# A change to a kernel

A Trainium2 kernel in raw Bass. Each change is traced through the code before it is run; then its result is given, and at the end why.

## The inputs

From the reference program:

~~~python
D_MODEL = 1024
BATCH = 1
SEQ = 512
DEPTH = 2
DEC_BATCH = 8
DEC_SEQ = 8
PAST_LEN = 4096
PAGE_SIZE = 128
N_MIXERS = 2
N_HEADS = 4
DK = D_MODEL // 8
DV = D_MODEL // 4
QK_W = N_HEADS * DK
V_W = N_HEADS * DV
CONV_W = 4
GATE_RANK = 16
GLA_NORMALIZER = 16.0
D_FF = ((8 * D_MODEL // 3 + 255) // 256) * 256
MLSTM_CHUNK = 64
GLA_CHUNK = 32
N_MLSTM = (DEPTH + 1) // 2
N_GLA = DEPTH // 2
EPS = 1e-6
kernel_name = 'hybrid_mlstm_gla_macaron_step'
_drawn_inputs = setup_inputs
def setup_inputs(seed: int = 0) -> dict:
    key = jax.random.key(seed)
    ks = jax.random.split(key, 24)
    nrm = lambda k, shape, s: jax.random.normal(k, shape, jnp.float32) * s
    mlstm_in_w = 2 * QK_W + 2 * V_W + 2 * N_HEADS
    gla_in_w = 2 * QK_W + 2 * V_W + GATE_RANK
    f_bias = jnp.linspace(3.0, 6.0, N_HEADS, dtype=jnp.float32)[None, :] + nrm(ks[15], (N_MLSTM, N_HEADS), 0.01)
    return {
        'x_prompt': nrm(ks[0], (BATCH, SEQ, D_MODEL), 1.0),
        'x_sample': nrm(ks[1], (DEC_BATCH, DEC_SEQ, D_MODEL), 1.0),
        'state_mlstm_C': nrm(ks[2], (N_MLSTM, DEC_BATCH, N_HEADS, DK, DV), 0.5),
        'state_mlstm_n': nrm(ks[3], (N_MLSTM, DEC_BATCH, N_HEADS, DK), 0.5),
        'state_mlstm_m': nrm(ks[4], (N_MLSTM, DEC_BATCH, N_HEADS), 0.5),
        'state_mlstm_conv': nrm(ks[5], (N_MLSTM, DEC_BATCH, CONV_W - 1, 2 * QK_W), 1.0),
        'state_gla_S': nrm(ks[6], (N_GLA, DEC_BATCH, N_HEADS, DK, DV), 0.5),
        'norm_w': 1.0 + nrm(ks[7], (DEPTH, 3, D_MODEL), 0.02),
        'final_norm_w': 1.0 + nrm(ks[8], (D_MODEL,), 0.02),
        'ffn_w_gate': nrm(ks[9], (DEPTH, 2, D_MODEL, D_FF), D_MODEL ** -0.5),
        'ffn_w_up': nrm(ks[10], (DEPTH, 2, D_MODEL, D_FF), D_MODEL ** -0.5),
        'ffn_w_down': nrm(ks[11], (DEPTH, 2, D_FF, D_MODEL), D_FF ** -0.5),
        'mlstm_w_in': nrm(ks[12], (N_MLSTM, D_MODEL, mlstm_in_w), D_MODEL ** -0.5),
        'mlstm_conv_w': nrm(ks[13], (N_MLSTM, CONV_W, 2 * QK_W), CONV_W ** -0.5),
        'mlstm_conv_b': nrm(ks[14], (N_MLSTM, 2 * QK_W), 0.01),
        'mlstm_b_i': nrm(ks[16], (N_MLSTM, N_HEADS), 0.1),
        'mlstm_b_f': f_bias,
        'mlstm_hnorm_w': 1.0 + nrm(ks[17], (N_MLSTM, V_W), 0.02),
        'mlstm_w_out': nrm(ks[18], (N_MLSTM, V_W, D_MODEL), V_W ** -0.5),
        'gla_w_in': nrm(ks[19], (N_GLA, D_MODEL, gla_in_w), D_MODEL ** -0.5),
        'gla_w_a2': nrm(ks[20], (N_GLA, GATE_RANK, QK_W), GATE_RANK ** -0.5),
        'gla_b_a': nrm(ks[21], (N_GLA, QK_W), 0.01),
        'gla_hnorm_w': 1.0 + nrm(ks[22], (N_GLA, V_W), 0.02),
        'gla_w_out': nrm(ks[23], (N_GLA, V_W, D_MODEL), V_W ** -0.5),
    }
def setup_inputs(seed=0):
    import zlib
    import numpy as np
    out = dict(_drawn_inputs(seed))
    spreads = {}
    factors = {'final_norm_w': 2.995, 'mlstm_hnorm_w': 3.27, 'gla_b_a': 8.0, 'gla_hnorm_w': 6.328}
    for name, (base, spread) in spreads.items():
        noise = np.random.default_rng([zlib.crc32(name.encode()), seed]).standard_normal(out[name].shape)
        drawn = base * np.exp(spread * noise) if base else spread * noise
        out[name] = __import__('jax').numpy.asarray(drawn.astype(out[name].dtype))
    for name, factor in factors.items():
        out[name] = (out[name] * factor).astype(out[name].dtype)
    return out
~~~

## The kernel

This version passes the check below. Parts that the changes do not touch are left out, as marked.

~~~python
import concourse.bass as bass
from concourse import mybir
from contextlib import ExitStack
import numpy as np
D_MODEL = 1024
SEQ, DEC_BATCH, DEC_SEQ = 512, 8, 8
N_HEADS, DK, DV = 4, 128, 256
CONV_W = 4
GATE_RANK = 16
GLA_NORMALIZER = 16.0
D_FF = 2816
EPS = 1e-6
P = 128
SAMPLE = DEC_BATCH * DEC_SEQ
TOK = SAMPLE + SEQ
HALF_TOK = TOK // 2
KT_X = D_MODEL // P
GROUPS = ((0, 8), (8, 8), (16, 6))
N_CH = SEQ // P
TT = 1 + N_CH
# ... lines 21 to 26 left out
QK_SCALE = DK ** -0.5
D_MAX = 1e12
N_NORMS = 7
SSQ_LAST = 4 * (N_NORMS - 1)
PLAIN = (5, 1, 1, 1)
# ... lines 32 to 55 left out
PHASES, N_PAIRS = schedule()
# ... lines 57 to 59 left out
    ones = np.ones((P, P), np.float32)
# ... lines 61 to 73 left out
C_ID, C_ONE, C_CAUSAL, C_CAUSAL_S = 0, P, 2 * P, 3 * P
# ... lines 75 to 97 left out
def program(nc, io):
# ... lines 99 to 101 left out
    with ctx:
        def sb(name, shape, dt=f32):
            return ctx.enter_context(nc.sbuf_tensor(name, shape, dt))
        def sem(name):
            return ctx.enter_context(nc.semaphore(name))
# ... lines 107 to 109 left out
        raw = sb("raw", [P, 2, RAW_ALL])
        w_hi, w_lo = sb("w_hi", [P, 4, KT_X * P], f32r), sb("w_lo", [P, 4, KT_X * P], f32r)
        h_hi = inner.enter_context(nc.sbuf_tensor("h_hi", [P, 8, TOK], f32r))
        h_lo = inner.enter_context(nc.sbuf_tensor("h_lo", [P, 8, TOK], f32r))
# ... lines 114 to 120 left out
        rstd = sb("rstd", [P, TOK])
        rstd_eps = sb("rstd_eps", [P, TT + 1])
        rstd_tok, eps = rstd_eps[:, 0:TT], rstd_eps[:, TT:TT + 1]
        norm_w = sb("norm_w", [P, N_NORMS, KT_X])
        head_w = sb("head_w", [P, 2, KT_X])
        cst = sb("cst", [P, C_ALL])
        level_mask = sb("level_mask", [P, len(LEVELS) + 1, P], mybir.dt.uint8)
        conv_w = inner.enter_context(nc.sbuf_tensor("conv_w", [P, KT_X, CONV_W + 1], f32))
# ... lines 129 to 157 left out
        ps = ctx.enter_context(nc.psum_tensor("ps", [P, 8, 512], f32))
        neg_w = sb("neg_w", [P, 4, KT_X // 2])
        def raw_slot(slot, n=KT_X * P):
# ... lines 161 to 164 left out
        ident, ones = cst[:, C_ID:C_ID + P], cst[:, C_ONE:C_ONE + P]
# ... lines 166 to 171 left out
        def T(i):
            return scratch[:, i, :]
        def T2(i):
            return scratch[:, i:i + 2, :]
        def cut2(ap):
            return ap.rearrange("p (c n) -> p c n", c=2)
# ... lines 178 to 197 left out
        def y_hi_of(h):
            return h_lo[:, 2 * h:2 * h + 2, :]
        def y_lo_of(h):
            return h_hi[:, h:h + N_HEADS + 1:N_HEADS, :]
        def two(ap):
            return ap.rearrange("p (a n) -> p a n", a=2)
        def half_of(ap, c):
            return ap[..., c * HALF_TOK:(c + 1) * HALF_TOK]
# ... lines 206 to 228 left out
        FIRST, SECOND = slice(0, HALF_TOK), slice(HALF_TOK, TOK)
# ... lines 230 to 233 left out
        x_in = [sem(f"x_in{i}") for i in range(4)]
        norm_in, const_in, state_in, state_out, out_done = (sem(n) for n in (
            "norm_in", "const_in", "state_in", "state_out", "out_done"))
        hi_done, lo_done, pe_done, psum_free = (sem(n) for n in ("hi_done", "lo_done", "pe_done", "psum_free"))
        tg_ready, silu_done, h_ready, hh_done, hl_ready = (sem(n) for n in (
            "tg_ready", "silu_done", "h_ready", "hh_done", "hl_ready"))
        sum_ready, unit_hi, unit_lo, product_done, copy_done, part_ready, gate_done = (sem(n) for n in (
            "sum_ready", "unit_hi", "unit_lo", "product_done", "copy_done", "part_ready", "gate_done"))
        t_ready, t_hi_done, t_lo_done = (sem(n) for n in ("t_ready", "t_hi_done", "t_lo_done"))
# ... lines 243 to 250 stand in the diff
        gates_done, gates_copied, rz_ready, rz_exp, rexp_ready, rexp_done, cols_done, cols_ready = (
            sem(n) for n in ("gates_done", "gates_copied", "rz_ready", "rz_exp", "rexp_ready", "rexp_done",
                             "cols_done", "cols_ready"))
        rows_out, bc_in, scores_done, ktok_done, e_ready, e_exp, qw_ready, ktok_ready, att_ready = (
            sem(n) for n in ("rows_out", "bc_in", "scores_done", "ktok_done", "e_ready", "e_exp", "qw_ready",
                             "ktok_ready", "att_ready"))
        u_done, states_ready, qn_ready, num_done, den_abs, den_ready, den_sq, ht_ready = (sem(n) for n in (
            "u_done", "states_ready", "qn_ready", "num_done", "den_abs", "den_ready", "den_sq", "ht_ready"))
        hsq_done, hsum_done, hvar_ready, hr_ready, y_ready, y_hi, y_lo, state_ready = (sem(n) for n in (
# ... lines 260 to 269 left out
        fsum_done = sem("fsum_done")
        final_ready, dve_chain, act_chain = sem("final_ready"), sem("dve_chain"), sem("act_chain")
        N_CONST = len(io["small"]) - 1
        CONST_ALL = 16 * N_CONST
        block = ctx.enter_context(nc.Block())
        @block.sync
        def _(sp):
# ... lines 277 to 302 left out
            def state_load(mixer, h):
                src, u = io["state_c"] if mixer == 0 else io["state_g"], N_HEADS * mixer + h
# ... lines 305 to 410 left out
        def _(pe):
            def split_product(out, w_pair, x_pair, first, last):
                (wh, wl), (xh, xl) = w_pair, x_pair
                for j, (a, b) in enumerate(((wh, xh), (wh, xl), (wl, xh))):
                    for o, c in out:
                        ins = nc.tensor.matmul(o, a, b[:, c] if c is not None else b,
                                               start=first and j == 0, stop=last and j == 2)
                return ins
            def src_waits(ph):
# ... lines 420 to 429 stand in the diff
                return ins
            XN = (lambda k: xn_hi[:, k, :], lambda k: xn_lo[:, k, :])
            Y = (lambda k: h_lo[:, k, :], lambda k: h_hi[:, k // 2 + N_HEADS * (k % 2), :])
            def feature_pair(ph, i, half, by_bank=False, first_norm=False):
# ... lines 434 to 436 left out
                for blk in range(2):
                    slot = 2 * half + blk
                    pe.wait_ge(lo_done, 2 * pair + blk + 1)
                    for cs in ((0,), (1,)) if by_bank and blk == 1 else ((0, 1),):
                        for k in range(ph["k"]):
# ... lines 442 to 448 stand in the diff
                            at = weight_at(ph["kind"], blk, k)
                            ws = slice(at * P, (at + 1) * P)
                            ins = split_product(out, (w_hi[:, slot, ws], w_lo[:, slot, ws]),
                                                (xh[:, k, :], xl[:, k, :]), k == 0, k == ph["k"] - 1)
                return ins
            def seven_pair(ph, i, half):
# ... lines 455 to 466 left out
                def x_tiles(pick, c):
                    return lambda k: (half_of(pick(xn_hi, k), c), half_of(pick(xn_lo, k), c))
                def t_tiles(t):
# ... lines 470 to 479 stand in the diff
                pe.wait_ge(copy_done, 3 * w + 1)
# ... lines 481 to 491 left out
            def token_sums(norm):
                pe.wait_ge(ssq_done, 4 * (norm + 1))
                if norm == 0:
                    pe.wait_ge(const_in, CONST_ALL)
                for j in range(3):
                    ins = nc.tensor.matmul(ps[:, j, HALF_TOK:HALF_TOK + 192], ones, T(5)[:, 192 * j:192 * (j + 1)],
                                           start=True, stop=True)
# ... lines 499 to 508 stand in the diff
                def iteration(i, first_norm=False, bank_wait=True, by_bank=(), seven=()):
                    for half in range(2):
# ... lines 511 to 513 left out
                        if half in seven:
# ... lines 515 to 523 stand in the diff
                    iteration(2, seven=(1,))
                    iteration(3, seven=(0, 1))
                elif consumer:
                    iteration(0, first_norm=True, seven=(1,))
# ... lines 528 to 580 left out
            def mix_qk(ph):
# ... lines 582 to 587 left out
                for pp in range(4):
# ... lines 589 to 592 left out
                    if pp == 3 and mixer == 1:
# ... lines 594 to 599 stand in the diff
                            ins = feature_block(2 * half + blk, 4 * half + 2 * blk, (k, k + 1), XN, KT_X)
# ... lines 601 to 622 left out
            def o_part(ph, h, blk, kh, piece=None):
                mixer, idx = ph["mixer"], O_AT[ph["mixer"]][h]
                pair, slot = ph["base"] + idx, 2 * (idx % 2) + blk
# ... lines 626 to 802 left out
            def first_out(ph, sums, tails):
# ... lines 804 to 819 stand in the diff
                    n = N_LEV * (h // 2) + j
# ... lines 821 to 941 left out
            def mix_out(ph):
                for pp in range(1, 4):
                    pair, half = ph["base"] + pp, pp % 2
                    pe.wait_ge(psum_free, pair - 1)
                    if pp == 1:
# ... lines 947 to 953 stand in the diff
                def sums(c):
                    pe.wait_ge(ssq_done, SSQ_LAST + 4 * (c + 1))
                    nc.tensor.matmul(ps[:, 6 + c, 0:HALF_TOK], ones, half_of(T(5), c), start=True, stop=True)\
                        .then_inc(fsum_done, 1)
                def piece(j, ks):
                    c, pp, bank = j // 4, j % 4, 2 * (j % 3)
                    for blk in range(2):
                        slot = 2 * pp + blk
# ... lines 962 to 971 left out
                early, last = range(ph["k"] - 1), range(ph["k"] - 1, ph["k"])
# ... lines 973 to 998 left out
        def _(act):
            chain = [0]
            def own(ins):
                chain[0] += 1
                ins.then_inc(act_chain, 1)
                act.wait_ge(act_chain, chain[0])
            def split(ph, i, half, first=False):
                pair = ph["base"] + 2 * i + half
                if not first:
                    act.wait_ge(pe_done, pair - 1)
                for blk in range(2):
                    slot = 2 * half + blk
                    act.wait_ge(raw_full[slot], 8 * (pair - half) + 16)
                    nc.scalar.activation(w_hi[:, slot, :], raw_slot(slot), ACT.Copy).then_inc(hi_done, 1)
# ... lines 1013 to 1023 left out
            def weights_high(ph, i, half):
                pair = ph["base"] + 2 * i + half
                act.wait_ge(pe_done, pair - 1)
                act.wait_ge(raw_full[2 * half], 8 * (pair - half) + 16)
                nc.scalar.activation(w_hi[:, 2 * half, :], raw_w(half), ACT.Copy).then_inc(hi_done, 1)
# ... lines 1029 to 1071 left out
            def t_high(ph, pp):
                n = 8 * ph["ffn"] + 2 * pp
                act.wait_ge(t_ready, n + 1)
                nc.scalar.activation(xn_hi[:, 2 * pp:2 * pp + 2, :], T2(3), ACT.Copy).then_inc(t_hi_done, 1)
# ... lines 1076 to 1078 left out
            def xn_high(norm, m):
                nc.scalar.activation(xn_hi[:, m, :], x[:, m, :], ACT.Copy, scale=norm_w[:, norm, m:m + 1])\
                    .then_inc(xn_hi_done, 1)
            def squares(norm, pp):
                if pp >= 2:
# ... lines 1084 to 1098 stand in the diff
                q = ph["plain"] + m
                act.wait_ge(tg_ready, q + 1)
# ... lines 1101 to 1106 left out
            def u_even(ph, pp):
# ... lines 1108 to 1110 left out
                nc.scalar.activation(T(3 + pp % 2), x[:, 2 * pp, :], ACT.Copy,
                                     scale=norm_w[:, ph["norm"], 2 * pp:2 * pp + 1]).then_inc(even_ready, 1)
            def early_even(ph, pp):
# ... lines 1114 to 1116 left out
                nc.scalar.activation(T(2), x[:, 2 * pp, :], ACT.Copy,
                                     scale=norm_w[:, ph["norm"], 2 * pp:2 * pp + 1]).then_inc(even_ready, 1)
            def feeds(j):
                return j + 1 < len(PHASES) and PHASES[j + 1]["kind"] == "G" and PHASES[j + 1]["skip"] == 1
# ... lines 1121 to 1124 left out
            def g_phase(j, ph):
                n = ph["pairs"] // 2
                def seven_half(i, half, last=False):
                    seven_rest(j, ph, i, half, last)
                    seven_rows(ph, i, half, last)
                if ph["group"]:
                    seven_start(ph, 0, 0)
                    with act.Fori(0, n - 1) as i:
# ... lines 1133 to 1143 stand in the diff
                        seven_half(i, 0)
                        seven_half(i, 1)
                else:
                    split_next(j, 0, 0)
# ... lines 1148 to 1155 stand in the diff
                    split_next(j, 1, 0)
                    u_even(ph, 2)
# ... lines 1158 to 1197 left out
            def mlstm_conv(base):
                def first_tap(m):
# ... lines 1200 to 1206 left out
                    nc.scalar.activation(conv_out_at(m), buf[:, 0:CONV_OUT], ACT.Identity,
                                         bias=conv_w[:, w, CONV_W:CONV_W + 1], scale=conv_w[:, w, 0:1])\
# ... lines 1209 to 1218 left out
            def mlstm_qk(j, ph):
                R, base = slice(0, N_HEADS), ph["base"]
# ... lines 1221 to 1230 stand in the diff
                silu(0)
                split(ph, 1, 1)
# ... lines 1233 to 1236 left out
                nc.scalar.activation(T(3)[R], T(3)[R], ACT.Exp).then_inc(rexp_done, 1)
# ... lines 1238 to 1257 left out
            def prompt_squares(mixer, h):
                act.wait_ge(ht_ready, N_HEADS * mixer + h + 1)
                nc.scalar.activation(T2(5)[:, :, SAMPLE:TOK], ps[:, 4:6, :], ACT.Square).then_inc(hsq_done, 1)
            def high_values(mixer, h):
# ... lines 1262 to 1266 left out
                for r in (0, SAMPLE):
# ... lines 1268 to 1279 stand in the diff
                    split(ph, idx // 2, idx % 2)
                def exponentials(h):
# ... lines 1282 to 1284 left out
                    nc.scalar.activation(e[:, 0:SEQ], e[:, 0:SEQ], ACT.Exp).then_inc(e_exp, 1)
# ... lines 1286 to 1336 left out
                split_at(9)
# ... lines 1338 to 1343 stand in the diff
                    if h >= 2:
                        act.wait_ge(dsum_ready, h - 1)
                    for j, (a, b) in enumerate(PIECES):
                        nc.scalar.activation(dec(h)[:, a:b], ps[:, bank + j, 0:b - a], ACT.Abs, bias=b_a[:, h:h + 1])
                        ins = nc.scalar.activation(T(8 + h % 2)[:, a:b], ps[:, bank + j, 0:b - a], ACT.Relu,
                                                   bias=neg_b_a[:, h:h + 1], scale=-1.0)
# ... lines 1350 to 1354 left out
                for h in heads:
                    nc.scalar.activation(dec(h), dec(h), ACT.Ln, bias=1.0).then_inc(dln_done, 1)
            def decay_out(heads):
                for h in heads:
                    act.wait_ge(dsum_ready, h + 1)
                    nc.scalar.activation(dec(h), dec(h), ACT.Exp, scale=-1.0 / GLA_NORMALIZER).then_inc(dec_ready, 1)
            def gla_qk(j, ph):
                for pp in range(4):
# ... lines 1363 to 1369 stand in the diff
                        decay_out((0, 1))
# ... lines 1371 to 1413 left out
            def last_down(j, ph):
                base, n = ph["base"], ph["k"] * P
                def late_split(pp):
                    act.wait_ge(pe_done, base)
                    for blk in range(2):
                        slot = 2 * (pp % 2) + blk
                        act.wait_ge(raw_full[slot], 8 * (base + 2) + 16)
                        nc.scalar.activation(late_weights(xn_hi, pp, blk, n), raw_slot(slot, n), ACT.Copy)\
                            .then_inc(hi_done, 1)
                def half_squares(i):
                    c, pp = i // 4, i % 4
                    act.wait_ge(psum_free, base + i + 1)
                    if pp >= 2:
                        act.wait_ge(ssq_done, SSQ_LAST + 4 * c + pp - 1)
# ... lines 1428 to 1435 stand in the diff
                late_split(3)
# ... lines 1437 to 1466 left out
        def _(pool):
            G = nc.gpsimd
# ... lines 1469 to 1511 left out
        def _(dve):
            V = nc.vector
            chain = [0]
            def own(ins):
                chain[0] += 1
                ins.then_inc(dve_chain, 1)
                dve.wait_ge(dve_chain, chain[0])
            def split(ph, i, half, blocks=range(2)):
                pair = ph["base"] + 2 * i + half
                for blk in blocks:
                    slot = 2 * half + blk
                    dve.wait_ge(hi_done, 2 * pair + blk + 1)
                    V.tensor_tensor(w_lo[:, slot, :], raw_slot(slot), w_hi[:, slot, :].bitcast(f32),
                                    ALU.subtract).then_inc(lo_done, 1)
# ... lines 1526 to 1536 left out
            def sum_2(ph, i, half):
                pair = ph["base"] + 2 * i + half
                dve.wait_ge(raw_full[2 * half], 8 * (pair - half) + 16)
                dve.wait_ge(sums_full[half], sums_at(ph, i, half))
                V.tensor_tensor(s2(half), raw_unit(half, S1_AT), raw_unit(half, W11_AT), ALU.add).then_inc(sum_ready, 1)
            def sum_4(ph, i, half):
                dve.wait_ge(sum_ready, 2 * (ph["seven"] + 2 * i + half) + 1)
                V.tensor_tensor(s4(half), raw_unit(half, W12_AT), s2(half), ALU.add).then_inc(sum_ready, 1)
            def weights_low(ph, i, half):
                dve.wait_ge(hi_done, 2 * (ph["base"] + 2 * i + half) + 1)
                V.tensor_tensor(w_lo[:, 2 * half, :], raw_w(half), w_hi[:, 2 * half, :].bitcast(f32), ALU.subtract)\
                    .then_inc(lo_done, 1)
            def sums_low(ph, i, half):
                w = ph["seven"] + 2 * i + half
                dve.wait_ge(unit_hi, 4 * w + 1)
                unit_low(half, U_S3, raw_unit(half, S3_AT)).then_inc(unit_lo, 1)
                dve.wait_ge(unit_hi, 4 * w + 2)
                unit_low(half, U_S2, s2(half)).then_inc(unit_lo, 1)
# ... lines 1555 to 1608 left out
            def sums_early(ph, i, half):
                sum_2(ph, i, half)
                sum_4(ph, i, half)
                weights_low(ph, i, half)
                sums_low(ph, i, half)
# ... lines 1614 to 1625 left out
            def u_low(ph, pp):
                n = 4 * ph["ffn"] + pp
                dve.wait_ge(u_sum, n + 1)
                dve.wait_ge(u_hi_done, n + 1)
                if pp == 0 and ph["ffn"] % 2:
                    dve.wait_ge(state_out, 32 * N_HEADS * (ph["ffn"] // 2 + 1))
                V.tensor_tensor(th_lo[:, :, pp, :], T2(0).rearrange("p a (c n) -> p (a c) n", c=2),
                                th_hi[:, :, pp, :].bitcast(f32), ALU.subtract).then_inc(u_lo_done, 1)
                dve.wait_ge(u_lo_done, n + 1)
            def feeds(j):
                return j + 1 < len(PHASES) and PHASES[j + 1]["kind"] == "G" and PHASES[j + 1]["skip"] == 1
# ... lines 1637 to 1658 left out
            def xn_low(norm, m):
                dve.wait_ge(xn_hi_done, KT_X * norm + m + 1)
                V.scalar_tensor_tensor(xn_lo[:, m, :], x[:, m, :], norm_w[:, norm, m:m + 1],
                                       xn_hi[:, m, :].bitcast(f32), ALU.mult, ALU.subtract).then_inc(xn_ready, 1)
            def add_squares(norm, pp):
                dve.wait_ge(sq_done, 4 * norm + pp + 1)
                if pp:
                    if pp > 1:
                        dve.wait_ge(ssq_done, 4 * norm + pp - 1)
                    V.tensor_tensor(T2(5), T2(5), T2(3), ALU.add).then_inc(ssq_done, 1)
# ... lines 1669 to 1681 stand in the diff
                pair = ph["base"] + m
                b = 4 * half
                V.tensor_tensor(cut2(T(0)), ps[:, b:b + 2, 0:HALF_TOK], cut2(rstd[:, :]), ALU.mult)\
# ... lines 1685 to 1694 left out
            def g_phase(j, ph):
                n = ph["pairs"] // 2
                if ph["group"]:
                    seven_pair(j, ph, 0, 0, None, False)
                    seven_pair(j, ph, 0, 1, (0, 0), False)
                    with dve.Fori(1, n - 1) as i:
# ... lines 1701 to 1708 stand in the diff
                    seven_pair(j, ph, 0, 1, None, False)
# ... lines 1710 to 1741 left out
            def x_ready(j, ph, pp):
                norm = ph["norm"] + 1
                if norm < N_NORMS - 1:
                    xn_low(norm, 2 * pp)
# ... lines 1746 to 1754 stand in the diff
                        after = PHASES[j + 1], 0, 0
                        sums_early(*after)
                    else:
                        split_next(j, pp // 2, pp % 2)
# ... lines 1759 to 1764 stand in the diff
            def log_sigmoid_in(z, t):
# ... lines 1766 to 1821 left out
            def taps(m):
                dve.wait_ge(tap_done, m + 1)
                out, w = conv_out_at(m), m // 2 + N_HEADS * (m % 2)
                for tap in range(1, CONV_W):
                    ins = V.scalar_tensor_tensor(out, conv_buf[:, m % 4, tap:tap + CONV_OUT],
                                                 conv_w[:, w, tap:tap + 1], out, ALU.mult, ALU.add)
                    if tap < CONV_W - 1:
                        own(ins)
                ins.then_inc(conv_ready, 1)
            def mlstm_qk(j, ph):
# ... lines 1832 to 1844 stand in the diff
                before_conv(2)
                before_conv(3)
                split(ph, 1, 1)
                row_maxima()
                taps(1)
                dve.wait_ge(pe_done, base + 3)
# ... lines 1851 to 1855 left out
                dve.wait_ge(pe_done, base + 4)
                before_conv(6)
                before_conv(7)
                split(PHASES[j + 1], 0, 1)
            def gla_qk(j, ph):
                for pp in range(4):
# ... lines 1862 to 1868 stand in the diff
                        V.tensor_tensor(low, low, rstd[0:GATE_RANK, :], ALU.mult).then_inc(alow_ready, 1)
                    for blk in range(2):
                        b = 4 * (pp % 2) + 2 * blk
                        dst, scale = (kt[:, pp, :], 1.0) if blk else (qt[:, pp, :], QK_SCALE)
# ... lines 1873 to 1930 left out
            def take_sample_updates(mixer, h, part, bank):
                dve.wait_ge(us_half, 2 * (N_HEADS * mixer + h) + part + 1)
                for b in range(4 * part, 4 * part + 4):
# ... lines 1934 to 1936 left out
                    ins = V.scalar_tensor_tensor(state_s[:, b, :], state_s[:, b, :], decay, upd, ALU.mult, ALU.add)
                ins.then_inc(state_ready if part else st_half, 1)
            def normed(mixer, h):
# ... lines 1940 to 1951 stand in the diff
                def take_columns():
                    dve.wait_ge(cols_done, 1)
                    src = ps[:, 7, 0:8 * TT].rearrange("p (t n) -> p t n", n=8)
                    V.tensor_copy(cols[0:SAMPLE, 0, :], src[0:SAMPLE, 0, :])
                    V.tensor_copy(cols[:, 1:, :], src[:, 1:, :]).then_inc(cols_ready, 1)
# ... lines 1957 to 2014 left out
                def variance(h):
                    dve.wait_ge(den_sq, h + 1)
                    dve.wait_ge(hsum_done, h + 1)
                    V.scalar_tensor_tensor(cut2(T(9)), ps[:, 6:8, 0:HALF_TOK], 1.0 / DV, cut2(T(3)),
                                           ALU.mult, ALU.add).then_inc(hvar_ready, 1)
# ... lines 2020 to 2068 left out
                take_sample(0, 3, 7)
                denominator(3)
# ... lines 2071 to 2078 stand in the diff
                def split_at(idx):
                    split(ph, idx // 2, idx % 2)
# ... lines 2081 to 2113 left out
                        .then_inc(ktok_ready, 1)
                def take_updates(h):
# ... lines 2116 to 2125 stand in the diff
                take_o(ph, 0, 0)
                take_level(0, 1), take_level(1, 1)
# ... lines 2128 to 2140 left out
                for h in range(2):
# ... lines 2142 to 2148 left out
                    take_sample_updates(1, h, 0, 4), take_level(h + 2, at + 3)
                    split_at(V_AT[1][h + 1] + 1)
# ... lines 2151 to 2157 stand in the diff
                        take_keys(1), take_diagonal(3)
                        low(1, 0)
# ... lines 2160 to 2169 left out
                take_sample_updates(1, 2, 0, 4)
                take_sample_updates(1, 2, 1, 6)
# ... lines 2172 to 2178 stand in the diff
                take_o(ph, 3, 0)
                take_updates(3)
                low(1, 2)
# ... lines 2182 to 2197 stand in the diff
                base, n = ph["base"], ph["k"] * P
                def late_split(pp):
                    for blk in range(2):
                        slot = 2 * (pp % 2) + blk
                        dve.wait_ge(hi_done, 2 * (base + pp) + blk + 1)
                        V.tensor_tensor(late_weights(xn_lo, pp, blk, n), raw_slot(slot, n),
                                        late_weights(xn_hi, pp, blk, n).bitcast(f32), ALU.subtract).then_inc(lo_done, 1)
# ... lines 2205 to 2210 left out
                def half_sum(i):
                    c, pp = i // 4, i % 4
                    dve.wait_ge(sq_done, 4 * (N_NORMS - 1) + i + 1)
                    if pp:
                        if pp > 1:
                            dve.wait_ge(ssq_done, SSQ_LAST + 4 * c + pp - 1)
                        t = half_of(T2(5), c)
                        V.tensor_tensor(t, t, half_of(T2(3), c), ALU.add).then_inc(ssq_done, 1)
                    if pp == 3:
# ... lines 2220 to 2230 stand in the diff
                        xs = half_of(x[:, m, :], c)
                        V.scalar_tensor_tensor(xs, xs, norm_w[:, N_NORMS - 1, m:m + 1], half_of(rstd[:, :], c),
# ... lines 2233 to 2237 left out
                late_split(3)
# ... lines 2239 to 2252 stand in the diff
                xn_low(0, 2 * pp + 1)
                if pp == 0:
                    for ffn, norm in enumerate((0, 2, 3, 5)):
# ... lines 2256 to 2273 left out
def kernel(**inputs):
# ... lines 2275 to 2328 left out
    for group in (arrays, small):
# ... lines 2330 to 2337 left out
    for name, shape in outs.items():
        io[name] = nc.dram_tensor("out_" + name, shape, mybir.dt.float32, kind="ExternalOutput").ap()
    io["rows"] = nc.dram_tensor("rows_all", (3, N_HEADS, TOK), mybir.dt.float32).ap()
# ... lines 2341 to 2350 left out
~~~

## The check

Each version is built for the chip and then run in the instruction-level simulator with its race detector on. The run must end, and the outputs must be finite and agree with the reference within bounds. A version can fail by a data race, a semaphore race, a deadlock, NaN or inf, wrong values, a read of memory that it has not written, or a refusal by the build. The simulator fills memory that was never written with NaN and refuses most reads of bytes that still belong to an earlier tile. The race detector takes semaphore waits and drains, with what follows from them, as order. Queue order serves between TensorE's matmuls and transposes, except in the row-tile case below; on another engine it does not order a compute instruction's write after an earlier compute instruction's read, whatever the distance. It also counts as data races, when nothing orders them, two engines on one PSUM bank and 32-partition quadrant, reads included; two matmuls from different row tiles of one tiling mode into one bank and quadrant; and two Pool instructions in which different Q7 cores both read or both write the same 16 partitions, the cores being counted from each operand's start partition. A wait on an engine's compute instruction covers its earlier compute instructions. Most reads of SBUF or PSUM bytes last written under another tensor's name are refused, padding included.

## Change 1, to the kernel above

~~~diff
--- before.py
+++ after.py
@@ -243,8 +243,8 @@
         feed_done = sem("feed_done")
         even_ready, u_sum, u_hi_done, u_lo_done, gate_ready, up_ready = (sem(n) for n in (
             "even_ready", "u_sum", "u_hi_done", "u_lo_done", "gate_ready", "up_ready"))
-        xn_hi_done, sq_done, xn_ready, ssq_done, var_ready, rstd_ready = (sem(n) for n in (
-            "xn_hi_done", "sq_done", "xn_ready", "ssq_done", "var_ready", "rstd_ready"))
+        xn_hi_done, sq_done, xn_ready, ssq_done, rstd_ready = (sem(n) for n in (
+            "xn_hi_done", "sq_done", "xn_ready", "ssq_done", "rstd_ready"))
         pre_ready, tap_done, conv_ready, tail_done, silu_qk, og_done, gate_hi_done, gate_lo_done = (
             sem(n) for n in ("pre_ready", "tap_done", "conv_ready", "tail_done", "silu_qk", "og_done",
                              "gate_hi_done", "gate_lo_done"))
@@ -420,10 +420,10 @@
                 if ph["kind"] == "D":
                     return [(0, hl_ready, ph["hidden"] - 1), (ph["k"] - 1, hl_ready, ph["hidden"])]
                 return [(k, xn_ready, KT_X * ph["norm"] + k + 2) for k in range(0, KT_X, 2)]
-            def feature_block(slot, bank, ks, src, k_all):
+            def feature_block(slot, bank, ks, src, k_all, halves=(0, 1)):
                 xh, xl = src
                 for k in ks:
-                    out = [(ps[:, bank + c, 0:HALF_TOK], slice(c * HALF_TOK, (c + 1) * HALF_TOK)) for c in range(2)]
+                    out = [(ps[:, bank + c, 0:HALF_TOK], slice(c * HALF_TOK, (c + 1) * HALF_TOK)) for c in halves]
                     ws = slice(k * P, (k + 1) * P)
                     ins = split_product(out, (w_hi[:, slot, ws], w_lo[:, slot, ws]), (xh(k), xl(k)),
                                         k == 0, k == k_all - 1)
@@ -442,7 +442,7 @@
                             for kk, s, v in waits:
                                 if blk == 0 and kk == k:
                                     pe.wait_ge(s, v)
-                            if first_norm and blk == 1 and k == (KT_X // 2 if ph["ffn"] else KT_X - 1):
+                            if first_norm and ph["skip"] == 1 and blk == 1 and k == KT_X // 2:
                                 feed_sums(ph["norm"])
                             out = [(ps[:, 4 * half + 2 * blk + c, 0:HALF_TOK],
                                     slice(c * HALF_TOK, (c + 1) * HALF_TOK)) for c in cs]
@@ -470,10 +470,10 @@
                     return lambda k: (th_hi[:, t, k, :], th_lo[:, t, k, :])
                 if ph["group"]:
                     pe.wait_ge(t_lo_done, 8 * (ph["ffn"] + 1))
-                else:
-                    pe.wait_ge(u_lo_done, 4 * (ph["ffn"] + 1))
                 pe.wait_ge(lo_done, 2 * pair + 1)
                 product(U_W11, b + 1, x_tiles(even, 0), True).then_inc(product_done, 1)
+                if not ph["group"]:
+                    pe.wait_ge(u_lo_done, 4 * (ph["ffn"] + 1))
                 pe.wait_ge(unit_lo, 4 * w + 1)
                 product(U_S3, b + 3, t_tiles(2), True).then_inc(product_done, 1)
                 pe.wait_ge(unit_lo, 4 * w + 2)
@@ -499,10 +499,8 @@
                 return ins
             def feed_sums(norm):
                 pe.wait_ge(ssq_done, 4 * (norm + 1))
-                if norm == 0:
-                    pe.wait_ge(const_in, CONST_ALL)
                 for c in range(2):
-                    ins = nc.tensor.matmul(ps[:, 5 + 2 * c, FIRST], ones, half_of(T(5), c), start=True, stop=True)
+                    ins = nc.tensor.matmul(ps[:, 4 + 2 * c, FIRST], ones, half_of(T(5), c), start=True, stop=True)
                 ins.then_inc(feed_done, 1)
             def phase(ph):
                 consumer = ph["kind"] == "G" and ph["group"] == 0
@@ -515,9 +513,9 @@
                             ins = seven_pair(ph, i, half)
                         else:
                             ins = feature_pair(ph, i, half, half in by_bank, first_norm and half == 0)
+                            if first_norm and half == 0 and ph["skip"] > 1:
+                                ins = token_sums(ph["norm"])
                         ins.then_inc(pe_done, 1)
-                        if first_norm and half == 0:
-                            pe.wait_ge(var_ready, ph["norm"] + 1)
                 if consumer and ph["skip"] > 1:
                     iteration(0, first_norm=True, bank_wait=ph["base"] > 0, by_bank=(1,))
                     iteration(1)
@@ -594,6 +592,10 @@
                         pe.wait_ge(z_taken, 2)
                     for blk in range(2):
                         pe.wait_ge(lo_done, 2 * pair + blk + 1)
+                        if pp == 1 and blk == 1:
+                            for c in range(2):
+                                ins = feature_block(2 * half + blk, 4 * half + 2 * blk, range(KT_X), XN, KT_X, (c,))
+                            continue
                         for k in range(0, KT_X, 2):
                             if pp == 0 and blk == 0:
                                 pe.wait_ge(xn_ready, KT_X * ph["norm"] + k + 2)
@@ -804,16 +806,19 @@
                 mixer, pair = ph["mixer"], ph["base"] + 8
                 pe.wait_ge(mx_free, MX_O[mixer][3])
                 pe.wait_ge(psum_free, pair)
-                pe.wait_ge(y_lo, N_HEADS * mixer + 3)
+                y = 2 * (N_HEADS * mixer + 3)
+                pe.wait_ge(y_lo, y)
                 pe.wait_ge(lo_done, 2 * pair + 1)
                 feature_block(0, 0, range(0, 6), Y, KT_X)
                 sums()
                 pe.wait_ge(lo_done, 2 * pair + 2)
                 feature_block(1, 2, range(0, 6), Y, KT_X)
                 tails()
-                pe.wait_ge(y_lo, N_HEADS * mixer + 4)
-                feature_block(0, 0, range(6, 8), Y, KT_X)
-                feature_block(1, 2, range(6, 8), Y, KT_X).then_inc(pe_done, 1)
+                for k in (6, 7):
+                    pe.wait_ge(y_lo, y + k - 5)
+                    feature_block(0, 0, (k,), Y, KT_X)
+                    ins = feature_block(1, 2, (k,), Y, KT_X)
+                ins.then_inc(pe_done, 1)
             def gla_mix(ph):
                 base = ph["base"]
                 def level(h, j):
@@ -947,7 +952,8 @@
                         pe.wait_ge(state_ready, N_HEADS * (ph["mixer"] + 1))
                     for blk in range(2):
                         pe.wait_ge(lo_done, 2 * pair + blk + 1)
-                        ins = feature_block(2 * half + blk, 4 * half + 2 * blk, range(KT_X), Y, KT_X)
+                        for cs in ((0,), (1,)) if pp == 1 and blk == 0 else ((0, 1),):
+                            ins = feature_block(2 * half + blk, 4 * half + 2 * blk, range(KT_X), Y, KT_X, cs)
                     ins.then_inc(pe_done, 1)
             def last_down(ph):
                 base, n = ph["base"], ph["k"] * P
@@ -1084,15 +1090,18 @@
                     act.wait_ge(ssq_done, 4 * norm + pp - 1)
                 nc.scalar.activation(T2(5) if pp == 0 else T2(3), x[:, 2 * pp:2 * pp + 2, :], ACT.Square)\
                     .then_inc(sq_done, 1)
-            def norm_root(n):
-                act.wait_ge(var_ready, n + 1)
-                nc.scalar.activation(rstd[:, :], T(7), ACT.Sqrt).then_inc(rstd_ready, 1)
-            def feed_log(ph):
-                act.wait_ge(feed_done, ph["ffn"] + 1)
-                nc.scalar.activation(cut2(T(7)), ps[:, 5:8:2, FIRST], ACT.Ln, bias=eps, scale=1.0 / D_MODEL)\
-                    .then_inc(var_ready, 1)
-            def feed_root(n):
-                act.wait_ge(var_ready, n + 1)
+            def log_exp_table():
+                nc.scalar.preload_act_table_set("natural_log_exp_and_others")
+            def norm_root(ph):
+                log_exp_table()
+                if ph["kind"] == "G" and ph["skip"] == 1:
+                    act.wait_ge(feed_done, ph["ffn"])
+                    own(nc.scalar.activation(cut2(T(7)), ps[:, 4:7:2, FIRST], ACT.Ln, bias=eps, scale=1.0 / D_MODEL))
+                else:
+                    act.wait_ge(pe_done, ph["base"] + 1)
+                    own(nc.scalar.activation(T(7).rearrange("p (j n) -> p j n", j=3),
+                                             ps[:, 0:3, HALF_TOK:HALF_TOK + 192], ACT.Ln, bias=eps,
+                                             scale=1.0 / D_MODEL))
                 nc.scalar.activation(rstd[:, :], T(7), ACT.Exp, scale=-0.5).then_inc(rstd_ready, 1)
             def evac_g(ph, i, half, between=None):
                 m = 2 * i + half
@@ -1133,11 +1142,10 @@
                         seven_half(i, 0)
                         seven_half(i, 1)
                 elif ph["skip"] == 1:
+                    weights_high(ph, 0, 1)
                     u_high(ph, 3)
-                    weights_high(ph, 0, 1)
+                    norm_root(ph)
                     sums_high(ph, 0, 1)
-                    feed_log(ph)
-                    feed_root(ph["norm"])
                     evac_g(ph, 0, 0, lambda: seven_start(ph, 0, 1))
                     seven_half(0, 1)
                     with act.Fori(1, n - 1) as i:
@@ -1148,8 +1156,7 @@
                     u_even(ph, 0)
                     u_even(ph, 1)
                     u_high(ph, 0)
-                    feed_log(ph)
-                    feed_root(ph["norm"])
+                    norm_root(ph)
                     evac_g(ph, 0, 0)
                     split_next(j, 0, 1)
                     evac_g(ph, 0, 1)
@@ -1221,10 +1228,11 @@
                 first_tap, silu = mlstm_conv(base)
                 split(ph, 0, 1)
                 gates_copy(0)
+                norm_root(ph)
                 split(ph, 1, 0)
-                norm_root(ph["norm"])
                 first_tap(0)
                 first_tap(1)
+                log_exp_table()
                 act.wait_ge(rz_ready, 1)
                 own(nc.scalar.activation(T(5)[R], T(5)[R], ACT.Exp))
                 nc.scalar.activation(T(5)[R], T(5)[R], ACT.Ln, bias=1.0).then_inc(rz_exp, 1)
@@ -1268,12 +1276,26 @@
                     nc.scalar.activation(vs_hi[r:r + SAMPLE, :], v_tok[0:SAMPLE, 0, h * DV:(h + 1) * DV], ACT.Copy)\
                         .then_inc(vs_hi_done, 1)
             def root(mixer, h):
-                act.wait_ge(hvar_ready, N_HEADS * mixer + h + 1)
-                own(nc.scalar.activation(T(9), T(9), ACT.Ln))
+                log_exp_table()
+                if mixer == 0:
+                    act.wait_ge(hvar_ready, h + 1)
+                    own(nc.scalar.activation(T(9), T(9), ACT.Ln))
+                else:
+                    bank = (4, 4, 6, 6)[h]
+                    act.wait_ge(hsum_done, N_HEADS + h + 1)
+                    nc.scalar.activation(cut2(T(9)), ps[:, bank:bank + 2, 0:HALF_TOK], ACT.Ln, bias=eps,
+                                         scale=1.0 / DV).then_inc(hvar_ready, 1)
+                    act.wait_ge(hvar_ready, N_HEADS + h + 1)
                 nc.scalar.activation(T(9), T(9), ACT.Exp, scale=-0.5).then_inc(hr_ready, 1)
             def high(mixer, h):
-                act.wait_ge(y_ready, N_HEADS * mixer + h + 1)
-                nc.scalar.activation(y_hi_of(h), T2(7), ACT.Copy).then_inc(y_hi, 1)
+                u = N_HEADS * mixer + h
+                if h < 3:
+                    act.wait_ge(y_ready, 2 * u + 2)
+                    nc.scalar.activation(y_hi_of(h), T2(7), ACT.Copy).then_inc(y_hi, 2)
+                else:
+                    for a in range(2):
+                        act.wait_ge(y_ready, 2 * u + a + 1)
+                        nc.scalar.activation(y_hi_of(h)[:, a, :], T(7 + a), ACT.Copy).then_inc(y_hi, 1)
             def mlstm_mix(j, ph):
                 base = ph["base"]
                 def split_at(idx):
@@ -1338,6 +1360,7 @@
                 root(0, 3)
                 high(0, 3)
             def decay_parts(heads):
+                log_exp_table()
                 for h in heads:
                     act.wait_ge(z_done, h + 1)
                     bank = (4, 6, 0, 2)[h]
@@ -1363,7 +1386,7 @@
                     split_next(j, pp // 2, pp % 2)
                     if pp == 0:
                         gates_copy(1)
-                        norm_root(ph["norm"])
+                        norm_root(ph)
                     if pp == 2:
                         decay_parts((0, 1))
                     if pp == 3:
@@ -1428,8 +1451,11 @@
                     nc.scalar.activation(half_of(T2(5) if pp == 0 else T2(3), c), half_of(x[:, 2 * pp:2 * pp + 2, :], c),
                                          ACT.Square).then_inc(sq_done, 1)
                 def half_root(c):
-                    act.wait_ge(var_ready, N_NORMS + c)
-                    nc.scalar.activation(half_of(rstd[:, :], c), half_of(T(7), c), ACT.Sqrt).then_inc(rstd_ready, 1)
+                    t = half_of(T(7), c)
+                    log_exp_table()
+                    act.wait_ge(fsum_done, c + 1)
+                    own(nc.scalar.activation(t, ps[:, 6 + c, 0:HALF_TOK], ACT.Ln, bias=eps, scale=1.0 / D_MODEL))
+                    nc.scalar.activation(half_of(rstd[:, :], c), t, ACT.Exp, scale=-0.5).then_inc(rstd_ready, 1)
                 split(ph, 0, 1)
                 late_split(2)
                 half_squares(0)
@@ -1669,13 +1695,6 @@
                 if pp == 3:
                     dve.wait_ge(ssq_done, 4 * norm + 3)
                     V.tensor_tensor(T(5), T(5), T(6), ALU.add).then_inc(ssq_done, 1)
-            def norm_variance():
-                own(V.tensor_scalar(T(7).rearrange("p (j n) -> p j n", j=3), ps[:, 0:3, HALF_TOK:HALF_TOK + 192],
-                                    1.0 / D_MODEL, EPS, ALU.mult, ALU.add))
-                V.reciprocal(T(7), T(7)).then_inc(var_ready, 1)
-            def norm_rstd(n):
-                norm_variance()
-                dve.wait_ge(rstd_ready, n + 1)
             def evac_g(ph, i, half):
                 m = 2 * i + half
                 q = ph["plain"] + m
@@ -1701,8 +1720,11 @@
                         seven_pair(j, ph, i, 0, (i - 1, 1), False)
                         seven_pair(j, ph, i, 1, (i, 0), False)
                 elif ph["skip"] == 1:
+                    weights_low(ph, 0, 1)
                     u_low(ph, 3)
-                    sums_early(ph, 0, 1)
+                    sum_2(ph, 0, 1)
+                    sums_low(ph, 0, 1)
+                    sum_4(ph, 0, 1)
                     dve.wait_ge(pe_done, ph["base"] + 1)
                     dve.wait_ge(rstd_ready, ph["norm"] + 1)
                     evac_g(ph, 0, 0)
@@ -1746,9 +1768,10 @@
                     xn_low(norm, 2 * pp + 1)
                 add_squares(norm, pp)
                 if feeds(j):
-                    if pp:
-                        u_low(PHASES[j + 1], pp - 1)
                     u_sums(PHASES[j + 1], pp)
+            def late_low(j, pp):
+                if pp and feeds(j):
+                    u_low(PHASES[j + 1], pp - 1)
             def d_phase(j, ph):
                 for pp in range(4):
                     if pp == 3 and not ph["last"]:
@@ -1759,6 +1782,8 @@
                     if ph["group"] == 0:
                         for n in ((0, 1), (2,), (3,), ())[pp]:
                             t_sums(ph, n)
+                    if ph["last"]:
+                        late_low(j, pp)
                     add_to_x(ph, pp, -0.5, final=ph["last"])
                     if ph["last"]:
                         x_ready(j, ph, pp)
@@ -1832,13 +1857,12 @@
                 base = ph["base"]
                 split(ph, 0, 1)
                 dve.wait_ge(pe_done, base + 1)
-                norm_variance()
-                split(ph, 1, 0)
                 dve.wait_ge(rstd_ready, ph["norm"] + 1)
                 V.memset(conv_buf[:, :, CONV_P:CONV_P + TAIL], 0.0)
                 before_conv(0)
                 before_conv(1)
                 row_logits()
+                split(ph, 1, 0)
                 taps(0)
                 row_sums()
                 dve.wait_ge(pe_done, base + 2)
@@ -1862,7 +1886,7 @@
                     split_next(j, pp // 2, pp % 2)
                     dve.wait_ge(pe_done, ph["base"] + pp + 1)
                     if pp == 0:
-                        norm_rstd(ph["norm"])
+                        dve.wait_ge(rstd_ready, ph["norm"] + 1)
                         dve.wait_ge(gates_copied, 2)
                         V.tensor_scalar(neg_b_a[:, :], b_a[:, :], -1.0, None, ALU.mult)
                         low = T(2)[0:GATE_RANK, :]
@@ -1940,12 +1964,18 @@
                 dve.wait_ge(hr_ready, N_HEADS * mixer + h + 1)
                 for a in range(2):
                     m = 2 * h + a
-                    ins = V.scalar_tensor_tensor(T(7 + a), T(7 + a), head_w[:, mixer, m:m + 1], T(9),
-                                                 ALU.mult, ALU.mult)
-                ins.then_inc(y_ready, 1)
+                    V.scalar_tensor_tensor(T(7 + a), T(7 + a), head_w[:, mixer, m:m + 1], T(9),
+                                           ALU.mult, ALU.mult).then_inc(y_ready, 1)
             def low(mixer, h):
-                dve.wait_ge(y_hi, N_HEADS * mixer + h + 1)
-                V.tensor_tensor(y_lo_of(h), T2(7), y_hi_of(h).bitcast(f32), ALU.subtract).then_inc(y_lo, 1)
+                u = N_HEADS * mixer + h
+                if h < 3:
+                    dve.wait_ge(y_hi, 2 * u + 2)
+                    V.tensor_tensor(y_lo_of(h), T2(7), y_hi_of(h).bitcast(f32), ALU.subtract).then_inc(y_lo, 2)
+                else:
+                    for a in range(2):
+                        dve.wait_ge(y_hi, 2 * u + a + 1)
+                        V.tensor_tensor(y_lo_of(h)[:, a, :], T(7 + a), y_hi_of(h)[:, a, :].bitcast(f32),
+                                        ALU.subtract).then_inc(y_lo, 1)
             def mlstm_mix(j, ph):
                 def split_at(idx):
                     split(ph, idx // 2, idx % 2)
@@ -2071,8 +2101,8 @@
                 split_at(9)
                 variance(3)
                 normed(0, 3)
+                low(0, 3)
                 take_sample_updates(0, 3, 0, 4)
-                low(0, 3)
                 take_sample_updates(0, 3, 1, 6)
             def gla_mix(j, ph):
                 base = ph["base"]
@@ -2116,10 +2146,6 @@
                     dve.wait_ge(state_out, 32 * (N_HEADS + h))
                     dve.wait_ge(u_done, N_HEADS + h + 1)
                     prompt_states(1, h).then_inc(states_ready, 1)
-                def variance(h, bank):
-                    dve.wait_ge(hsum_done, N_HEADS + h + 1)
-                    V.tensor_scalar(cut2(T(9)), ps[:, bank:bank + 2, 0:HALF_TOK], 1.0 / DV, EPS, ALU.mult, ALU.add)\
-                        .then_inc(hvar_ready, 1)
                 split_at(1)
                 take_rstd(1)
                 take_diagonal(0), take_diagonal(1)
@@ -2151,7 +2177,6 @@
                     take_sample_updates(1, h, 1, 4), take_level(h + 2, at + 4)
                     take_v(ph, h + 1, 0)
                     take_prompt(1, h), take_level(h + 2, at + 5)
-                    variance(h, 4)
                     if h == 0:
                         normed(1, 0), take_level(2, 7)
                         take_v(ph, 1, 1)
@@ -2172,7 +2197,6 @@
                 take_v(ph, 3, 1)
                 take_prompt(1, 2)
                 take_v(ph, 3, 2)
-                variance(2, 6)
                 split_at(8)
                 take_keys(3)
                 normed(1, 2)
@@ -2182,16 +2206,16 @@
                 take_o(ph, 3, 1)
                 take_sample(1, 3, 7)
                 take_prompt(1, 3)
-                variance(3, 6)
                 split_at(9)
                 normed(1, 3)
+                low(1, 3)
                 take_sample_updates(1, 3, 0, 4)
-                low(1, 3)
                 take_sample_updates(1, 3, 1, 6)
             def mix_out(j, ph):
                 for pp in range(4):
                     if pp:
                         split_next(j, pp // 2, pp % 2)
+                    late_low(j, pp)
                     add_to_x(ph, pp, 1.0, final=True)
                     x_ready(j, ph, pp)
             def last_down(j, ph):
@@ -2220,11 +2244,6 @@
                         dve.wait_ge(ssq_done, SSQ_LAST + 4 * c + 3)
                         t = half_of(T(5), c)
                         V.tensor_tensor(t, t, half_of(T(6), c), ALU.add).then_inc(ssq_done, 1)
-                def half_variance(c):
-                    t = half_of(T(7), c)
-                    dve.wait_ge(fsum_done, c + 1)
-                    own(V.tensor_scalar(t, ps[:, 6 + c, 0:HALF_TOK], 1.0 / D_MODEL, EPS, ALU.mult, ALU.add))
-                    V.reciprocal(t, t).then_inc(var_ready, 1)
                 def finals(c):
                     dve.wait_ge(rstd_ready, N_NORMS + c)
                     for m in range(KT_X):
@@ -2239,14 +2258,12 @@
                 for i in range(1, 5):
                     half_add(i)
                     half_sum(i)
-                half_variance(0)
                 for i in range(5, 7):
                     half_add(i)
                     half_sum(i)
                 finals(0)
                 half_add(7)
                 half_sum(7)
-                half_variance(1)
                 finals(1)
             for pp in range(4):
                 xn_low(0, 2 * pp)
~~~

### Trace

1. Hunks in order.
 - Semaphores: `var_ready` removed.
 - PE: `feature_block` gains `halves`. `feed_sums` is limited to `skip == 1`, moves from banks 5,7 to 4,6 and loses its `const_in` wait. `seven_pair` waits on `u_lo_done` after its first product. `skip > 1` now uses `token_sums`, and the `var_ready` wait goes. `mix_qk` pp 1 blk 1 and `mix_out` pp 1 blk 0 run bank by bank. `first_out` counts `y_lo` by half head.
 - ACT: `norm_root` does Ln from PSUM, then Exp. `weights_high` goes before `u_high`. `root`, `high`, `decay_parts`, `half_root` change, and table preloads are added.
 - DVE: variances removed, `sum_4` after `sums_low`, `late_low` before `add_to_x`, `split(ph, 1, 0)` after `row_logits`. `normed`/`low` counts double, and `low(.,3)` precedes the sample updates.

2. Does `feed_done` still count correctly? `PLAIN = (5, 1, 1, 1)`, so ffn 0 takes `token_sums` and ffns 1, 2, 3 call `feed_sums` once each. `act.wait_ge(feed_done, ph["ffn"])` asks for 1, 2, 3. Closed by that line. The removed `const_in` wait served norm 0; `token_sums` keeps `if norm == 0: pe.wait_ge(const_in, CONST_ALL)`.

3. ffn 0 sums. The feature pair fills banks 0-3, columns 0:288. `token_sums` then writes banks 0-2, columns 288:480, with `start=True`. Per the Trainium skill's PSUM page, this clears bits over the bank without touching data; the feature groups there are finished, so nothing is lost. `pe_done` now rides on the last sum, and ACT waits `ph["base"] + 1`. The result is [P,3,192] = 576 columns, matching T(7). PE goes on to banks 4-7 while ACT reads 0-2. DVE reads banks 0,1 in `evac_g`; in the skip-1 branch `rstd_ready` precedes it. The corresponding lines of the ffn 0 branch are left out.

4. Banks 4 and 6 for ffn 1 to 3. May `feed_sums` meet an old reader? It waits `ssq_done, 4 * (norm + 1)`, which DVE reaches after its last `add_to_x` and squares, so those reads are over. May PE overwrite the sums before the Ln, since `pe.wait_ge(var_ready, ...)` is gone? With half 1, b = 4:
 - the first product goes to bank 5, which Ln does not read (`ps[:, 4:7:2, FIRST]` is 4 and 6);
 - U_S3 goes to bank 7 after `unit_lo, 4 * w + 1`;
 - `unit_lo` needs `unit_hi` from `sums_high`, which ACT issues after `norm_root`, whose `own` waits for the Ln.
 Later products stand behind the same wait. The wait that disappeared is replaced by this chain.

5. `u_lo_done` after the W11 product: that product reads `x_tiles(even, 0)`, i.e. xn, not `th_hi`. `t_tiles(2)` comes after the wait. Closed.

6. Start of skip 1. ACT: `weights_high` (waits `pe_done` for pair-1 = base), `u_high(3)`, `norm_root`, `sums_high`. DVE: `weights_low`, `u_low(3)`, `sum_2`, `sums_low`, `sum_4`. PE reaches `feed_sums` in half 0 needing earlier weights, `psum_free`, `xn_ready` and `ssq_done`, so `feed_done` comes. Could `sums_high` want the s4 sum before `unit_hi` 4w+2? The DVE lines tie 4w+1 and 4w+2 to S3 and s2 only; the body of `sums_high` is left out. `sum_2` gives odd and `sum_4` even `sum_ready`, order kept.

7. `norm_root` in the mixers. mLSTM: DVE waits `pe_done` base+1 then `rstd_ready`, so it does not read banks 0-2 during the Ln. ACT issues `norm_root` before `split(ph, 1, 0)`; both want `pe_done` base+1. DVE's `split(ph, 1, 0)` now follows `before_conv(0)`, `before_conv(1)`, `row_logits`. Does one of these need pair base+2? `gates_copy(0)` on ACT already precedes ACT's split, so the gates cannot depend on that pair. ACT's `first_tap(0)` follows its split, and `taps(0)` follows DVE's. No cycle in the printed lines. GLA: the Ln comes after `gates_copy(1)`, and DVE waits `rstd_ready` before `low`. PE reuse of banks 0-2 at pp 2 awaits DVE's reads, hence the Ln.

8. Bank-by-bank orders. pp 1, blk 1: slot 3, banks 6 then 7, k 0..7 each. Each bank starts at k = 0 and stops at k = 7, columns 0:288 or 288:576 of x. Same sums. Lines after the k loop are left out, so what `continue` passes over cannot be seen. `mix_out` pp 1 blk 0: bank 4 then 5, same.

9. y counts. `normed` adds 2 per head. `high` for h < 3 waits 2u+2 and adds 2; h = 3 waits 2u+1, 2u+2, adding 1 each. `low` mirrors it. `first_out` for mixer 0: 6, then 7 for k = 6, 8 for k = 7; mixer 1: 14, 15, 16. Tile k = 6 reads h_lo[6] and h_hi[3]; `y_lo_of(3)` is h_hi 3 and 7, so a = 0 is k = 6 and a = 1 is k = 7. Agrees. `low(.,3)` earlier waits only on ACT, whose inputs `y_ready` are already given.

10. `root` in mixer 1. Banks (4,4,6,6) equal the removed `variance(h, 4)` twice, `(2, 6)`, `(3, 6)`. `hvar_ready`: DVE gives 1..4, ACT waits for 4 in `root(0, 3)`, then ACT gives 5..8; increments are ordered. Is T(9) still read by `normed(h-1)` when the Ln writes it? `hsum_done` of h follows `ht_ready` of `take_prompt(1, h)`, and T(7), T(8) hold each head's values until `normed`. For h = 1 and 3 `normed(1, h-1)` is printed ahead of `take_prompt(1, h)`. For h = 2 the call to `normed(1, 1)` is left out, but the next prompt tile reuses T(7).

11. Does ACT's read of banks 4,5 meet a DVE read? PE's own sum write to those banks required DVE to be off them. `take_sample_updates(1, 3, 0, 4)` follows `normed`, which waits `hr_ready`. `take_level` banks are left out. The operand `eps` is a [P,1] SBUF bias already used by the old `feed_log`; PSUM is a legal ScalarE input.

12. `late_low`: `u_low(pp-1)` now precedes `add_to_x(pp)`. Could ACT's `u_high(pp-1)` sit behind something needing `add_to_x(pp)`? Then DVE waits on `u_hi_done` forever. ACT's order in those phases is left out; `u_sum` for pp-1 is already given by `u_sums` one trip before. T2(0) is still read before `u_sums(pp)` rewrites it. At pp = 1 the `state_out` wait depends on state DMA, not on this DVE step.

13. `half_root`: Ln reads bank 6+c after `fsum_done`, while `half_add` reads banks 0-5. `rstd_ready` reaches 7 and 8, as `finals` asks (`N_NORMS + c`). Ln and Exp share the set named in `preload_act_table_set`, per the Trainium skill's ScalarE page. rstd = exp(-0.5 ln(var + eps)) equals the old formula.

14. Weighing. No printed line yields a fault. The riskiest access is the Ln on banks 4 and 6 without the PE wait, closed by `pe.wait_ge(unit_lo, 4 * w + 1)` behind ACT's order. Remaining doubt lies in ACT's unprinted place for `u_high` against `late_low` (a hang), and unprinted level banks (a bank race). The forecast is that it passes.

Verdict before the run: it passes the check (chance of passing: 76 in 100).

### Result

The version failed with a data race.

~~~text
RaceCondition: Single-core race (core 0)
READ(raw) without proper synchronization with prior op WRITE(raw) that updates raw_full2 to 432, but this READ only waited on raw_full2 >= 416. The prior op is SDMA packets on HWDGE queue of SP (qSPDynamicHW) engines 0,1,2,3,4,5,6,7,8,9,10,11,12,13,14,15 (#171 on engine 0).
Prior Instruction I-529 :  SP DMACopy wait:S[lo_done]>=103 out=[dt.float32@raw_set+2624:[[5248, 128], [1, 1024]]] in=[dt.float32@in_w_gu_set+6553600:[[2048, 128], [1, 1024]]] queue=qSPDynamicHW mode=Copy oob_is_err=True cce_op=AluOpType.bypass single_packet=False ant_dge_precooked=True  update:S[raw_full2]+=16
Current Instruction I-19803 : DVE TensorTensor wait:S[sums_full1]>=160 out=[dt.float32@scratch_set+5184:[[5760, 128], [1, 512]]] in=[dt.float32@raw_set+4224:[[5248, 128], [1, 512]], dt.float32@raw_set+3136:[[5248, 128], [1, 512]]] op=AluOpType.add  update:S[sum_ready]++1
~~~

## Trying a fix

The message sets `sum_2` of half 1 (I-19803, one input at raw+3136, 512 wide) against SP's DMA into raw+2624..3647, which brings `raw_full2` to 432. The read's 416 = 8·50+16 makes its pair 51; 432 belongs to pair 53, same half. That DMA waits only for `lo_done` 103 = 2·51+1, which pair 51's `weights_low` gives. The change put `weights_low(ph, 0, 1)` ahead of `sum_2` and `sum_4` in the skip-1 branch, so the buffer is released before they read W11 and W12; W12 likely lies in the same 1024 columns. Both sums must precede that increment, as in `sums_early`. Moving them up, rather than restoring the old order, keeps `weights_low` before `u_low(ph, 3)` and `sums_low` after it.

~~~diff
--- before.py
+++ after.py
@@ -1721,9 +1721,9 @@
                         seven_pair(j, ph, i, 1, (i, 0), False)
                 elif ph["skip"] == 1:
+                    sum_2(ph, 0, 1)
+                    sum_4(ph, 0, 1)
                     weights_low(ph, 0, 1)
                     u_low(ph, 3)
-                    sum_2(ph, 0, 1)
                     sums_low(ph, 0, 1)
-                    sum_4(ph, 0, 1)
                     dve.wait_ge(pe_done, ph["base"] + 1)
                     dve.wait_ge(rstd_ready, ph["norm"] + 1)
~~~

A wait on `lo_done` 103 now covers both sums, since they stand earlier on DVE, so the next DMA cannot pass them. Counts stay the same. The new risk is that `s2` and `s4` are written before `u_low(ph, 3)` reads T2(0): `s2(1)` is T(9) by the message's offset 5184, and `s4` likely lies outside T(0) and T(1). A fault hidden elsewhere in the large change weighs more. Chance of passing: 80 in 100.

The patched version passed the check.

The run confirms that with both sums ahead of `weights_low` the race is gone and no second fault shows; it was not run on a chip. The patch cures the fault. It gives up `weights_low` ahead of the two sums and `sums_low` ahead of `sum_4`, and keeps `weights_low` before `u_low(ph, 3)`. The places of `W12_AT` and `s4` were guessed, because their lines are left out. The message names only `sum_2`; whether `sum_4` also had to move was not tested. The change's other hunks were not tested alone.

## Why change 1 failed

The rule that decides comes from the code and the message: every read of a buffer by a compute instruction must be ordered before its refill by a DMA that another engine issues, through a wait that the refill stands behind. Here the refill's printed wait is on `lo_done`, so the read of W11 had to come before that increment. Before the change, `sums_early` kept `sum_2` and `sum_4` ahead of `weights_low`, which gives it.

A chip would likely be harmed (not run). The Trainium skill's DMA page says that DMA engines do not wait on semaphores; the issuing sequencer does. The refill can therefore land before the add, which would mix two pairs' weights.

The trace in hindsight. Step 6 is the failing place. It wrote out DVE's new order, "`weights_low`, `u_low(3)`, `sum_2`, `sums_low`, `sum_4`", but tested only producers: whether `feed_done`, `sum_ready` and `unit_hi` would arrive. It never asked what `lo_done` releases. Step 1 listed "`sum_4` after `sums_low`" and missed that `weights_low` now precedes `sum_2`.

The printed code gave the warning. `sum_2` reads `raw_unit(half, W11_AT)` and `sum_4` reads `raw_unit(half, W12_AT)`, while `weights_low` reads `raw_w(half)` and ends with `.then_inc(lo_done, 1)`. In `split`, too, the increment of `lo_done` sits on the subtraction that reads `raw_slot(slot)`.

Step 14's "No printed line yields a fault" falls with step 6. Its two named doubts, a hang around `late_low` and a race on the level banks, were not what the message reported, and the patched version passed with those parts of the code unchanged.

To carry over. When a change reorders reads of a DMA-fed buffer around an instruction whose increment lets the next load be issued, list every reader of the bytes that the load overwrites and check that each still completes before that increment, or before another one that the load waits for.
